# A change to a kernel

A Trainium2 kernel in Tile for eight cores. Each change is traced through the code before it is run; then its result is given, and at the end why.

## The inputs

From the reference program:

~~~python
D_MODEL = 1024
BATCH = 1
SEQ = 1024
DEPTH = 1
N_META = 16
CONF_DIM = D_MODEL
CONF_KERNEL = 31
SSM_EXPAND = 2
D_INNER = SSM_EXPAND * D_MODEL
SSM_HEADDIM = 64
SSM_HEADS = D_INNER // SSM_HEADDIM
SSM_GROUPS = 4
HEADS_PER_GROUP = SSM_HEADS // SSM_GROUPS
D_STATE = 128
SSM_CONV = 7
CHUNK = 128
META_PAD = CHUNK - N_META
XBC_DIM = D_INNER + 2 * SSM_GROUPS * D_STATE
D_FF = -(-8 * D_MODEL // (3 * 256)) * 256
IN_SPLITS = (CONF_DIM, CONF_DIM, D_INNER, D_INNER, SSM_GROUPS * D_STATE, SSM_GROUPS * D_STATE,
             SSM_HEADS, SSM_HEADS, D_MODEL, D_MODEL)
IN_DIM = sum(IN_SPLITS)
EPS = 1e-6
kernel_name = "gated_conformer_bissd_hybrid_block"
_first_inputs = setup_float32
_narrow_inputs = setup_float32
~~~

## The kernel

This version passes the check below. Lines that stand in the diff are not repeated here, as marked.

~~~python
import numpy as np
import ml_dtypes
from concourse import mybir
import concourse.bass as bass
from concourse.kernels.custom_comms import mesh
AF = mybir.ActivationFunctionType
OP = mybir.AluOpType
BF = mybir.dt.bfloat16
F32 = mybir.dt.float32
ALL = ("core_a", "core_b", "hbm")
G8 = [list(range(8))]
T = 1040
NEG = -1.0e30
def input_shard_spec():
    return {
        "conv_dw_w": (None, None, ALL),
        "conv_dw_b": (None, ALL),
        "dt_bias_f": (None, ALL),
        "dt_bias_b": (None, ALL),
# ... lines 20 to 25 stand in the diff
    q = np.arange(128)[None, :]
    tri = np.concatenate([(p <= q), (p >= q), (p > q), (p < q), np.ones((128, 128)), (p == q)], axis=1).astype(np.float32)
    ident = (p == q).astype(np.float32)
    maskf = np.where(p <= q, 0.0, NEG)
    maskb = np.where(p >= q, 0.0, NEG)
    r = np.arange(128)
    onesA = np.zeros((128, 4, 128), np.float32)
    for i in range(4):
        onesA[32 * i + 12:32 * i + 24, i, :] = 1.0
    blk = np.zeros((128, 4), np.float32)
    blk[r, r // 32] = 1.0
    ind = np.zeros((128, 4), np.float32)
    ind[r, r % 4] = 1.0
    bfc = np.concatenate([ident, maskf, maskb, np.ones((128, 128)), onesA.reshape(128, 512), blk, ind], axis=1)
    return tri, bfc.astype(ml_dtypes.bfloat16)
def kernel(tc, ins, outs):
    nc = tc.nc
    V, S, P, PE = nc.vector, nc.scalar, nc.gpsimd, nc.tensor
    tri_np, bfc_np = _consts()
    tri_d = nc.inline_tensor(tri_np, name="c_tri")
    bfc_d = nc.inline_tensor(bfc_np, name="c_bf")
    pid = nc.sync.partition_id()
    grp = pid // 2
    from contextlib import ExitStack
    with ExitStack() as es:
# ... lines 51 to 113 stand in the diff
        ones = bfc[:, 384:512]
        onesA = bfc[:, 512:1024].rearrange("p (i l) -> p i l", i=4)
# ... lines 116 to 260 stand in the diff
        a4 = adt.rearrange("p c (d h) -> p c d h", d=2)
        mm(cview[:, :, 0], tri[:, 0:128], a4[:, :, 0], True, True)
        mm(cview[:, :, 1], tri[:, 128:256], a4[:, :, 1], True, True)
# ... lines 264 to 280 stand in the diff
                sv = src[:, 0:8, :].rearrange("p c (d h) -> p c d h", d=2)
                V.tensor_copy(o, sv)
                if i < 2:
                    V.tensor_tensor(sv, sv, o, OP.subtract)
        split(VL, 0, Q2[:])
        split(VR, 12, cumv)
        tl, tr = ps(BF), ps(BF)
        for j in range(4):
            PE.transpose(tl[:, j * 128:(j + 1) * 128], VL[:, 2 * j:2 * j + 2].rearrange("p c d r -> p (c d r)"), ident)
            PE.transpose(tr[:, j * 128:(j + 1) * 128], VR[:, 2 * j:2 * j + 2].rearrange("p c d r -> p (c d r)"), ident)
        for j in range(4):
            V.tensor_tensor(L4[:, j], tl[:, j * 128:(j + 1) * 128].unsqueeze(1).to_broadcast([128, 4, 128]),
# ... lines 293 to 333 stand in the diff
            return Pst[:, c + 1, 256:512]
        def rec(E, src, c, d0):
            tmp_ = rtmp[d0]
            E.tensor_tensor(tmp_[:].rearrange("p (h q) -> p h q", h=4), src.rearrange("p (h q) -> p h q", h=4),
                            dec[:, c, 4 * d0:4 * d0 + 4].unsqueeze(2).to_broadcast([128, 4, 64]), OP.mult)
            o = Pst[:, c, 256 * d0:256 * d0 + 256]
            E.tensor_tensor(o, tmp_[:], o, OP.add)
        for c in range(7):
            rec(V, SF(c), c, 0)
# ... lines 343 to 348 stand in the diff
            g = ps()
            mm(g[:, 0:128], cv[:, 2, j0:j0 + 128], cv[:, 3, j0:j0 + 128], True, True)
            gs_ = gsm[c % 2]
            S.activation(gs_[:], g[:, 0:128], AF.Copy)
            j = c // 2
            for d0, e_, msk, cc in [(0, ef, maskf, cf), (1, eb, maskb, cb)]:
                i = (c % 2) * 2 + d0
                b = ps()
                R_ = R4[:, j].rearrange("p h l -> p (h l)")
                mm(b[:], ident, msk.unsqueeze(1).to_broadcast([128, 4, 128]), True, False)
                mm(b[:], L4[:, j, i], R_, False, True)
                S.activation(e_[:], b[:].rearrange("p (h l) -> p h l", h=4), AF.Exp)
                if d0 == 1 and c == 7:
                    continue
                b = ps()
                mm(b[:], onesA[:, i], R_, True, True)
                S.activation(cc[:], b[:].rearrange("p (h l) -> p h l", h=4), AF.Exp)
                V.tensor_tensor(cc[:], cc[:], cv[:, 3, j0:j0 + 128].unsqueeze(1).to_broadcast([128, 4, 128]), OP.mult)
            V.tensor_tensor(m_[:], ef[:], eb[:], OP.add)
            V.tensor_tensor(m2[:], m_[:], gs_[:].unsqueeze(1).to_broadcast([128, 4, 128]), OP.mult)
            if c % 4 == 0:
                ypb = [ps(), ps()]
            for pr in range(2):
                for step in range(3):
                    for hh in range(2):
                        h = 2 * pr + hh
                        o = ypb[pr][64 * hh:64 * hh + 64, (c % 4) * 128:(c % 4) * 128 + 128]
                        last = 2 if c < 7 else 1
                        if step == 0:
                            mm(o, xbt[:, c, 64 * h:64 * h + 64], m2[:, h], True, False)
                        elif step == 1:
                            mm(o, SF(c)[:, 64 * h:64 * h + 64], cf[:, h], False, last == 1)
                        elif c < 7:
# ... lines 382 to 433 stand in the diff
                dd = 4 * hf + dt4
# ... lines 435 to 461 stand in the diff
                dd = 4 * hf + dt4
                for k in range(16):
# ... lines 464 to 491 stand in the diff
            bg, bu = ps(), ps()
            for k in range(8):
# ... lines 494 to 505 stand in the diff
            for hf in range(2):
                mm(dn[hf][:], h1T[:, k], wd[:, k, 512 * hf:512 * hf + 512], k == 0, k == 21)
        for hf in range(2):
            V.tensor_tensor(h3[:, 512 * hf:512 * hf + 512], dn[hf][:], h2[:, 512 * hf:512 * hf + 512], OP.add)
# ... lines 510 to 518 stand in the diff
~~~

## The check

Each version is built for the chip and then run in the instruction-level simulator with its race detector on. The run must end, and the outputs must be finite and agree with the reference within bounds. A version can fail by a data race, a semaphore race, a deadlock, NaN or inf, wrong values, a read of memory that it has not written, or a refusal by the build. The simulator fills memory that was never written with NaN and refuses most reads of bytes that still belong to an earlier tile. Tile gives a tile its slot at its first write; tiles of one tag take their slots in the order in which the code first writes them, while other ready work may be reordered; a deadlock over slots is found when the kernel is built.

## Change 1, to the kernel above

~~~diff
--- before.py
+++ after.py
@@ -20,6 +20,7 @@
         "a_log_f": (None, ALL),
         "a_log_b": (None, ALL),
         "ssm_d": (None, ALL),
+        "ssm_norm_w": (None, ALL),
     }
 def _consts():
     p = np.arange(128)[:, None]
@@ -51,63 +52,79 @@
         W = es.enter_context(tc.sbuf_pool(name="W", bufs=1))
         X = es.enter_context(tc.sbuf_pool(name="X", bufs=1))
         PS = es.enter_context(tc.psum_pool(name="PS", bufs=8))
-        top = [0]
-        def A(name, shape, dt=BF, at=None):
-            n = int(np.prod(shape[1:])) * mybir.dt.size(dt)
-            n = (n + 63) // 64 * 64
-            if at is None:
-                at = top[0]
-                top[0] += n
-            return X.tile(list(shape), dt, name=name, tag=name, offset=at)
+        class Reg:
+            def __init__(self, pool, start, end):
+                self.pool, self.p, self.end, self.start = pool, start, end, start
+            def __call__(self, name, shape, dt=BF):
+                n = int(np.prod(shape[1:])) * mybir.dt.size(dt)
+                n = (n + 31) // 32 * 32
+                at = self.p
+                self.p += n
+                assert self.p <= self.end, (name, self.p, self.end)
+                return self.pool.tile(list(shape), dt, name=name, tag=name, offset=at)
         def ps(dt=F32):
             return PS.tile([128, 512 if dt == F32 else 1024], dt, name="b", tag="b")
         def mm(out, lhsT, rhs, start, stop):
             return PE.matmul(out, lhsT, rhs, start=start, stop=stop)
         wcs = W.tile([128, 24, 1024], BF, name="wcs", tag="wcs", offset=0)
-        wo = W.tile([128, 8, 1024], BF, name="wo", tag="wo", offset=49152)
-        hnT = A("hnT", [128, 8, T])
-        wA = A("wA", [128, 8, 1288])
-        dgs = A("dgs", [128, 28, 128])
-        th = A("th", [128, 1024])
-        assert top[0] >= 45056
-        xt0 = top[0]
-        top[0] += 6144
-        junk = A("junk", [128, 1024])
-        dg0 = top[0]
-        dgc = A("dgc", [128, 31, 128])
-        raw = A("raw", [128, 4, T + 6])
-        apad = A("apad", [128, T + 16])
-        cv = A("cv", [128, 4, T])
-        sz = A("sz", [128, 2, 1024])
-        xbt = A("xbt", [128, 9, 384])
-        assert top[0] >= 90112, top[0]
-        xt = [A(f"xt{i}", [128, 1024], at=dg0 + 7936 + 2048 * i) for i in range(9)]
-        bfc = A("bfc", [128, 1032])
-        vrow = A("vrow", [128, 128])
-        vec = A("vec", [128, 128], F32)
-        st = A("st", [128, 32], F32)
-        smalls = A("smalls", [128, 64], F32)
-        vT = A("vT", [128, 8, 2, 128])
-        aR = A("aR", [128, 8, 128])
-        gR = A("gR", [128, 8, 2, 128])
-        vR = A("vR", [128, 8, 2, 128])
-        lns = A("lns", [128, 6, 128], F32)
-        half = A("half", [128, 128], F32)
-        ov0 = top[0]
-        gT = A("gT", [128, 8, 2, 128])
-        aC = A("aC", [128, 1024])
-        tri = A("tri", [128, 768], F32)
-        VL = A("VL", [128, 8, 2, 32])
-        VR = A("VR", [128, 8, 2, 32])
-        L4 = A("L4", [128, 4, 4, 128])
-        R4 = A("R4", [128, 4, 4, 128])
-        Pst = A("Pst", [128, 9, 512])
-        rtmp = [A(f"rtmp{i}", [128, 256]) for i in range(2)]
-        xw = [A(f"xw{i}", [128, 2, 4, 64], at=dg0 + 12288 + 1024 * i) for i in range(2)]
-        gsm = [A(f"gsm{i}", [128, 128], at=dg0 + 15360 + 256 * i) for i in range(2)]
-        vtmp = A("vtmp", [128, 512], at=dg0 + 14336)
-        print("SBUF X bytes", top[0], ov0)
-        sm = [[A(f"sm{i}_{k}", [128, 4, 128], at=dg0 + 1024 * (6 * i + k)) for k in range(6)] for i in range(2)]
+        RW_ = Reg(W, 49152, 65536)
+        sm = [[RW_(f"sm{i}_{k}", [128, 4, 128]) for k in range(6)] for i in range(2)]
+        xw = [RW_(f"xw{i}", [128, 2, 4, 64]) for i in range(2)]
+        R0 = Reg(X, 0, 45056)
+        hn = R0("hn", [128, 8, 8, 128])
+        hm = R0("hm", [128, 8, 16])
+        wt = {}
+        for key, w in [("dt", 8), ("gg", 128), ("gv", 128), ("xs", 256), ("B", 128), ("C", 128), ("z", 256), ("gc", 128), ("gs", 128)]:
+            wt[key] = R0("w_" + key, [128, 8, w])
+        mine = R0("mine", [128, 8, 128])
+        xm = R0("xm", [128, 1024])
+        xsc = R0("xsc", [128, 1024])
+        R1 = Reg(X, 45056, 90112)
+        dgc = R1("dgc", [128, 31, 128])
+        dgs = R1("dgs", [128, 28, 128])
+        raw0 = R1.p
+        raw = R1("raw", [128, 4, T + 6])
+        raw1 = R1.p
+        apad = R1("apad", [128, T + 16])
+        cv = R1("cv", [128, 4, T])
+        sz = R1("sz", [128, 2, 1024])
+        xbt = R1("xbt", [128, 9, 384])
+        R2 = Reg(X, 90112, 147200)
+        bfc = R2("bfc", [128, 1032])
+        vrow0 = R2("vrow0", [128, 128])
+        vrow = R2("vrow", [128, 128])
+        vec0 = R2("vec0", [128, 8], F32)
+        vec = R2("vec", [128, 128], F32)
+        st = R2("st", [128, 16], F32)
+        smalls = R2("smalls", [128, 64], F32)
+        half = R2("half", [128, 8], F32)
+        dcol_bf = R2("dcol", [128, 2])
+        dtb_bf = R2("dtb", [128, 16])
+        D = [R2(f"D{i}", [128, 9, 8], F32) for i in range(8)]
+        dec = R2("dec", [128, 9, 8], F32)
+        wst = R2("wst", [128, 9, 8], F32)
+        Q2 = R2("Q2", [128, 9, 8], F32)
+        tri = R2("tri", [128, 768], F32)
+        xown = R2("xown", [128, 1024])
+        th0 = R2.p
+        th = R2("th", [128, 1024])
+        vt0 = R2.p
+        vT = R2("vT", [128, 8, 264])
+        vt1 = R2.p
+        vR = R2("vR", [128, 8, 264])
+        aR = R2("aR", [128, 8, 128])
+        gR = R2("gR", [128, 8, 2, 128])
+        mc = R2("mc", [128, 8, 128])
+        lns = R2("lns", [128, 4, 128], F32)
+        gt0 = R2.p
+        VL = R2("VL", [128, 8, 2, 32])
+        VR = R2("VR", [128, 8, 2, 32])
+        R2.p = gt0 + 4096
+        ssd0 = R2.p
+        L4 = R2("L4", [128, 4, 4, 128])
+        R4 = R2("R4", [128, 4, 4, 128])
+        Pst = R2("Pst", [128, 9, 512])
+        ssd1 = R2.p
         ident = bfc[:, 0:128]
         maskf = bfc[:, 128:256]
         maskb = bfc[:, 256:384]
@@ -116,145 +133,137 @@
         blk = bfc[:, 1024:1028]
         ind = bfc[:, 1028:1032]
         x = ins["x"][0]
-        nc.sync.dma_start(out=bfc[:], in_=bfc_d[:, :])
         win = ins["w_in"][0].rearrange("(k p) n -> p k n", p=128)
-        NT = 9
-        xtiles = {}
-        def load_x(c):
-            t = xt[c]
-            if c == 8:
-                nc.sync.dma_start(out=t[0:16], in_=ins["meta_tokens"][:, :])
-            else:
-                nc.sync.dma_start(out=t[:], in_=x[c * 128:(c + 1) * 128, :])
-            return t
-        V.memset(smalls[:, 0:1], -0.5)
-        order = [8, 0, 1, 2, 3, 4, 5, 6, 7]
-        xts = [load_x(c) for c in order]
+        nc.sync.dma_start(out=xown[:], in_=x[bass.ds(pid * 128, 128), :])
+        nc.scalar.dma_start(out=vrow0[0:8, :], in_=ins["norm_mix"][0].rearrange("(r c) -> r c", c=128))
+        nc.scalar.dma_start(out=bfc[:], in_=bfc_d[:, :])
+        nc.sync.dma_start(out=xm[0:16], in_=ins["meta_tokens"][:, :])
+        def wl(key, o, w, off):
+            nc.sync.dma_start(out=wt[key][:, :, o:o + w], in_=win[:, :, bass.ds(off, w)])
+        wl("gg", 0, 128, pid * 128 + 1024)
+        wl("gv", 0, 128, pid * 128)
+        wl("dt", 0, 4, pid * 4 + 7168)
+        wl("dt", 4, 4, pid * 4 + 7200)
+        wl("xs", 0, 256, pid * 256 + 4096)
+        wl("B", 0, 128, grp * 128 + 6144)
+        wl("C", 0, 128, grp * 128 + 6656)
+        wl("z", 0, 256, pid * 256 + 2048)
+        wl("gc", 0, 128, pid * 128 + 7232)
+        wl("gs", 0, 128, pid * 128 + 8256)
+        nc.sync.dma_start(out=wcs[:, 0:8], in_=ins["conv_out_w"][0].rearrange("(k p) n -> p k n", p=128))
+        nc.sync.dma_start(out=wcs[:, 8:24], in_=ins["ssm_out_w"][0].rearrange("(k p) n -> p k n", p=128))
+        V.memset(half[:], -0.5)
         V.memset(vrow[:], 0.0)
-        V.memset(smalls[:, 0:1], -0.5)
+        def norm_t(t, n, dst, i):
+            ss, rr, r2 = st[:, i:i + 1], st[:, 2 + i:3 + i], st[:, 4 + i:5 + i]
+            S.activation(th[:n], t[:n], AF.Square, accum_out=ss[:n])
+            V.tensor_scalar(rr[:n], ss[:n], 1.0 / 1024, 1e-6, OP.mult, OP.add)
+            P.tensor_tensor(r2[:n], rr[:n], half[:n, 0:1], OP.pow)
+            V.tensor_scalar(xsc[:n], t[:n], r2[:n], None, OP.mult)
+            pp = ps(BF)
+            for k in range(8):
+                PE.transpose(pp[:, k * 128:k * 128 + n], xsc[:n, k * 128:(k + 1) * 128], ident[:n, :n])
+            V.tensor_tensor(dst, pp[:].rearrange("p (k t) -> p k t", k=8)[:, :, :n],
+                            vec0[:].unsqueeze(2).to_broadcast([128, 8, n]), OP.mult)
+        pt = ps(BF)
+        PE.transpose(pt[:, 0:8], vrow0[0:8, :], ident[0:8, 0:8])
+        V.tensor_copy(vec0[:], pt[:, 0:8])
+        norm_t(xown, 128, mine[:], 0)
+        mesh.tile_mesh_allgather_device(tc, hn[:].rearrange("p r k t -> p r (k t)"), mine[:].rearrange("p k t -> p (k t)"),
+                                        "R p f -> S p R f", replica_groups=G8)
+        norm_t(xm, 16, hm[:], 1)
         rows = 0
         RW = {}
-        def vload(eng, keys, src, n, view=None):
+        def vload(keys, src, n):
             nonlocal rows
-            dst = vrow[rows:rows + n, :]
-            eng.dma_start(out=dst, in_=src)
+            nc.scalar.dma_start(out=vrow[rows:rows + n, :], in_=src)
             for k_, r_ in keys:
                 RW[k_] = rows + r_
             rows += n
         sreg = nc.scalar.partition_id()
         sg2 = sreg // 2
-        Q = nc.scalar
         sw = ins["ssm_conv_w"][0]
         sbias = ins["ssm_conv_b"][0:1, :]
-        vload(Q, [("nm", 0)], ins["norm_mix"][0].rearrange("(r c) -> r c", c=128), 8)
-        vload(Q, [("dww", 0)], ins["conv_dw_w"][0], 31)
-        vload(Q, [("sw0", 0)], sw[:, bass.ds(sreg * 256, 128)], 7)
-        vload(Q, [("sw1", 0)], sw[:, bass.ds(sreg * 256 + 128, 128)], 7)
-        vload(Q, [("sw2", 0)], sw[:, bass.ds(sg2 * 128 + 2048, 128)], 7)
-        vload(Q, [("sw3", 0)], sw[:, bass.ds(sg2 * 128 + 2560, 128)], 7)
-        vload(Q, [("sb0", 0), ("sb1", 1)], sbias[0, bass.ds(sreg * 256, 256)].rearrange("(r c) -> r c", c=128), 2)
-        vload(Q, [("sb2", 0)], sbias[:, bass.ds(sg2 * 128 + 2048, 128)], 1)
-        vload(Q, [("sb3", 0)], sbias[:, bass.ds(sg2 * 128 + 2560, 128)], 1)
-        vload(Q, [("dwb", 0)], ins["conv_dw_b"][:, :], 1)
-        vload(Q, [("nf", 0)], ins["norm_ffn"][0].rearrange("(r c) -> r c", c=128), 8)
-        vload(Q, [("lg", 0)], ins["conv_ln_g"][0].rearrange("(r c) -> r c", c=128), 8)
-        vload(Q, [("lb", 0)], ins["conv_ln_b"][0].rearrange("(r c) -> r c", c=128), 8)
-        vload(Q, [("nw", 0)], ins["ssm_norm_w"][0].rearrange("(r c) -> r c", c=128), 16)
+        vload([("dww", 0)], ins["conv_dw_w"][0], 31)
+        vload([("sw0", 0)], sw[:, bass.ds(sreg * 256, 128)], 7)
+        vload([("sw1", 0)], sw[:, bass.ds(sreg * 256 + 128, 128)], 7)
+        vload([("sw2", 0)], sw[:, bass.ds(sg2 * 128 + 2048, 128)], 7)
+        vload([("sw3", 0)], sw[:, bass.ds(sg2 * 128 + 2560, 128)], 7)
+        vload([("sb0", 0), ("sb1", 1)], sbias[0, bass.ds(sreg * 256, 256)].rearrange("(r c) -> r c", c=128), 2)
+        vload([("sb2", 0)], sbias[:, bass.ds(sg2 * 128 + 2048, 128)], 1)
+        vload([("sb3", 0)], sbias[:, bass.ds(sg2 * 128 + 2560, 128)], 1)
+        vload([("dwb", 0)], ins["conv_dw_b"][:, :], 1)
+        vload([("nf", 0)], ins["norm_ffn"][0].rearrange("(r c) -> r c", c=128), 8)
+        vload([("lg", 0)], ins["conv_ln_g"][0].rearrange("(r c) -> r c", c=128), 8)
+        vload([("lb", 0)], ins["conv_ln_b"][0].rearrange("(r c) -> r c", c=128), 8)
+        vload([("nw", 0)], ins["ssm_norm_w"][0].rearrange("(r c) -> r c", c=128), 2)
         assert rows <= 128
-        pg = nc.gpsimd.partition_id()
-        dcol_bf = A("dcol", [128, 2])
-        dtb_bf = A("dtb", [128, 16])
         for i, k in enumerate(["dt_bias_f", "dt_bias_b", "a_log_f", "a_log_b"]):
-            nc.gpsimd.dma_start(out=dtb_bf[:, 4 * i:4 * i + 4], in_=ins[k][0:1, :].to_broadcast([128, 4]))
-        nc.gpsimd.dma_start(out=tri[:], in_=tri_d[:, :])
+            nc.scalar.dma_start(out=dtb_bf[:, 4 * i:4 * i + 4], in_=ins[k][0:1, :].to_broadcast([128, 4]))
+        nc.scalar.dma_start(out=tri[:], in_=tri_d[:, :])
         sd = ins["ssm_d"][:, :]
         for h in range(4):
-            nc.gpsimd.dma_start(out=dcol_bf[64 * (h % 2):64 * (h % 2) + 64, h // 2:h // 2 + 1],
+            nc.scalar.dma_start(out=dcol_bf[64 * (h % 2):64 * (h % 2) + 64, h // 2:h // 2 + 1],
                                 in_=sd[0:1, h:h + 1].to_broadcast([64, 1]))
-        OFF = dict(gv=0, gg=128, xs=256, B=512, C=640, z=768, gc=1024, gs=1152, dt=1280)
-        def wl(o, w, off):
-            nc.sync.dma_start(out=wA[:, :, o:o + w], in_=win[:, :, bass.ds(off, w)])
-        wl(OFF["gg"], 128, pid * 128 + 1024)
-        wl(OFF["gv"], 128, pid * 128)
-        wl(OFF["xs"], 256, pid * 256 + 4096)
-        wl(OFF["B"], 128, grp * 128 + 6144)
-        wl(OFF["C"], 128, grp * 128 + 6656)
-        wl(OFF["dt"], 4, pid * 4 + 7168)
-        wl(OFF["dt"] + 4, 4, pid * 4 + 7200)
-        wl(OFF["z"], 256, pid * 256 + 2048)
-        wl(OFF["gc"], 128, pid * 128 + 7232)
-        wl(OFF["gs"], 128, pid * 128 + 8256)
-        nc.sync.dma_start(out=wcs[:, 0:8], in_=ins["conv_out_w"][0].rearrange("(k p) n -> p k n", p=128))
-        nc.sync.dma_start(out=wcs[:, 8:24], in_=ins["ssm_out_w"][0].rearrange("(k p) n -> p k n", p=128))
-        nc.sync.dma_start(out=wo[:], in_=ins["w_o"][0].rearrange("(k p) n -> p k n", p=128))
         pt = ps(BF)
         PE.transpose(pt[:, 0:128], vrow[:], ident)
         V.tensor_copy(vec[:], pt[:, 0:128])
         def vc(key, j=0):
             return vec[:, RW[key] + j:RW[key] + j + 1]
-        for i, c in enumerate(order):
-            t = xts[i]
-            n = 16 if c == 8 else 128
-            ss, rr, r2 = st[:, i:i + 1], st[:, 9 + i:10 + i], st[:, 18 + i:19 + i]
-            S.activation(junk[:n], t[:n], AF.Square, accum_out=ss[:n])
-            V.tensor_scalar(rr[:n], ss[:n], 1.0 / 1024, 1e-6, OP.mult, OP.add)
-            P.tensor_tensor(r2[:n], rr[:n], smalls[:n, 0:1], OP.pow)
-            V.tensor_scalar(t[:n], t[:n], r2[:n], None, OP.mult)
-            pp = ps(BF)
-            for k in range(8):
-                PE.transpose(pp[:, k * 128:k * 128 + n], t[:n, k * 128:(k + 1) * 128], ident[:n, :n])
-            j0 = 0 if c == 8 else 16 + c * 128
-            V.tensor_tensor(hnT[:, :, j0:j0 + n], pp[:].rearrange("p (k t) -> p k t", k=8)[:, :, :n],
-                            vec[:, RW["nm"]:RW["nm"] + 8].unsqueeze(2).to_broadcast([128, 8, n]), OP.mult)
-        SEG = [(16, 512), (528, 512)]
-        def proj(o, meta):
-            outp = []
-            segs = SEG + ([(0, 16)] if meta else [])
-            for (s, n) in segs:
-                b = ps()
-                for k in range(8):
-                    mm(b[:, :n], wA[:, k, o:o + 128], hnT[:, k, s:s + n], k == 0, k == 7)
-                outp.append((b, s, n))
-            return outp
         for k in range(31):
-            e = V if k % 2 else P
-            e.tensor_scalar(dgc[:, k], ident, vc("dww", k), 0.5, OP.mult, OP.mult)
+            V.tensor_scalar(dgc[:, k], ident, vc("dww", k), 0.5, OP.mult, OP.mult)
         for i in range(4):
             for k in range(7):
-                e = V if k % 2 else P
-                e.tensor_scalar(dgs[:, i * 7 + k], ident, vc(f"sw{i}", k), None, OP.mult)
+                V.tensor_scalar(dgs[:, i * 7 + k], ident, vc(f"sw{i}", k), None, OP.mult)
         P.memset(apad[:, T:T + 16], 0.0)
         P.memset(raw[:, :, 0:3], 0.0)
         P.memset(raw[:, :, T + 3:T + 6], 0.0)
-        for (bg, s, n), (bv, _, _) in zip(proj(OFF["gg"], True), proj(OFF["gv"], True)):
+        dr, ab, dtt, lnd, adt, cumv, sufv, tmp = [z_[:] for z_ in D]
+        P.memset(dr, -60.0)
+        P.memset(vT[:, :, 256:264], 0.0)
+        P.memset(VL[:], 0.0)
+        P.memset(VR[:], 0.0)
+        P.memset(VL[:, :, :, 12:24], 1.0)
+        P.memset(VR[:, :, :, 0:12], 1.0)
+        nega = smalls[:, 32:40]
+        S.activation(nega, dtb_bf[:, 8:16], AF.Exp)
+        V.tensor_scalar(nega, nega, -1.0, None, OP.mult)
+        SEG = [(16, 512), (528, 512)]
+        def proj(w, meta):
+            outp = []
+            for (s, n) in SEG + ([(0, 16)] if meta else []):
+                b = ps()
+                for k in range(8):
+                    r_ = hn[:, (s - 16) // 128:(s - 16) // 128 + 4, k, :] if n == 512 else hm[:, k, :]
+                    o_ = b[:].rearrange("p (r t) -> p r t", r=4) if n == 512 else b[:, :16]
+                    mm(o_, w[:, k, :], r_, k == 0, k == 7)
+                outp.append((b, s, n))
+            return outp
+        dps = ps()
+        for c in range(9):
+            n = 128 if c < 8 else 16
+            for k in range(8):
+                mm(dps[:n, c * 8:c * 8 + 8], hn[:, c, k, :] if c < 8 else hm[:, k, :], wt["dt"][:, k, :], k == 0, k == 7)
+        V.tensor_tensor(D[0][:, 0:8, :], dps[:, 0:64].rearrange("p (c e) -> p c e", c=8),
+                        dtb_bf[:, 0:8].unsqueeze(1).to_broadcast([128, 8, 8]), OP.add)
+        V.tensor_tensor(D[0][:16, 8, :], dps[:16, 64:72], dtb_bf[:16, 0:8], OP.add)
+        V.scalar_tensor_tensor(ab, dr, -1.0, dr, OP.mult, OP.min)
+        for (bg, s, n), (bv, _, _) in zip(proj(wt["gg"], True), proj(wt["gv"], True)):
             tt = th[:, (s - 16) % 1024:(s - 16) % 1024 + n] if n == 512 else smalls[:, 16:32]
             S.activation(tt, bg[:, :n], AF.Tanh, scale=0.5)
             V.scalar_tensor_tensor(apad[:, s:s + n], tt, 1.0, bv[:, :n], OP.add, OP.mult)
-        for i, o in enumerate([OFF["xs"], OFF["xs"] + 128, OFF["B"], OFF["C"]]):
-            for (b, s, n) in proj(o, True):
-                S.activation(raw[:, i, 3 + s:3 + s + n], b[:, :n], AF.Copy)
-        dps = ps()
-        for c in range(9):
-            n = 128 if c < 8 else 16
-            j0 = 16 + c * 128 if c < 8 else 0
-            for k in range(8):
-                mm(dps[:n, c * 8:c * 8 + 8], hnT[:, k, j0:j0 + n], wA[:, k, 1280:1288], k == 0, k == 7)
-        D = [A(f"D{i}", [128, 9, 8], F32) for i in range(8)]
-        dr, ab, dtt, lnd, adt, cumv, sufv, tmp = [z_[:] for z_ in D]
-        P.memset(dr, -60.0)
-        V.tensor_tensor(D[0][:, 0:8, :], dps[:, 0:64].rearrange("p (c e) -> p c e", c=8),
-                        dtb_bf[:, 0:8].unsqueeze(1).to_broadcast([128, 8, 8]), OP.add)
-        V.tensor_tensor(D[0][:16, 8, :], dps[:16, 64:72], dtb_bf[:16, 0:8], OP.add)
-        nega = smalls[:, 32:40]
-        S.activation(nega, dtb_bf[:, 8:16], AF.Exp)
-        V.tensor_scalar(nega, nega, -1.0, None, OP.mult)
-        V.scalar_tensor_tensor(ab, dr, -1.0, dr, OP.mult, OP.min)
         S.activation(ab, ab, AF.Exp)
         S.activation(ab, ab, AF.Ln, bias=1.0)
         V.scalar_tensor_tensor(dtt, dr, 0.0, ab, OP.max, OP.add)
         V.tensor_scalar(tmp, dtt, 1e-18, None, OP.max)
         S.activation(lnd, tmp, AF.Ln)
         V.tensor_tensor(adt, dtt, nega.unsqueeze(1).to_broadcast([128, 9, 8]), OP.mult)
+        for i, w in enumerate([wt["xs"][:, :, 0:128], wt["xs"][:, :, 128:256], wt["B"], wt["C"]]):
+            for q, (b, s, n) in enumerate(proj(w, True)):
+                if q == 0:
+                    S.activation(raw[:, i, 3 + s:3 + s + n], b[:, :n], AF.Copy)
+                else:
+                    V.tensor_copy(raw[:, i, 3 + s:3 + s + n], b[:, :n])
         cps = ps()
         cview = cps[:, 0:72].rearrange("p (c d h) -> p c d h", c=9, d=2)
         sview = cps[:, 72:144].rearrange("p (c d h) -> p c d h", c=9, d=2)
@@ -264,17 +273,19 @@
         mm(sview[:, :, 0], tri[:, 256:384], a4[:, :, 0], True, True)
         mm(sview[:, :, 1], tri[:, 384:512], a4[:, :, 1], True, True)
         mm(cps[:, 144:216], tri[:, 512:640], adt.rearrange("p c e -> p (c e)"), True, True)
-        dec = A("dec", [128, 9, 8], F32)
-        wst = A("wst", [128, 9, 8], F32)
         V.tensor_copy(cumv, cps[:, 0:72].rearrange("p (c e) -> p c e", c=9))
         V.tensor_tensor(sufv, cps[:, 72:144].rearrange("p (c e) -> p c e", c=9), lnd, OP.add)
-        Qv = lnd
-        P.memset(VL[:], 0.0)
-        P.memset(VR[:], 0.0)
-        P.memset(VL[:, :, :, 12:24], 1.0)
-        P.memset(VR[:, :, :, 0:12], 1.0)
-        Q2 = A("Q2", [128, 9, 8], F32)
         V.tensor_tensor(Q2[:], lnd, cumv, OP.subtract)
+        S.activation(dec[:], cps[:, 144:216].rearrange("p (c e) -> p c e", c=9), AF.Exp)
+        S.activation(wst[:], sufv, AF.Exp)
+        aC = X.tile([128, 1024], BF, name="aC", tag="aC", offset=th0)
+        for hf in range(2):
+            b = ps()
+            for k in range(31):
+                o = 512 * hf + 1 + k
+                mm(b[:], dgc[:, k], apad[:, o:o + 512], k == 0, k == 30)
+            S.activation(aC[:, 512 * hf:512 * hf + 512], b[:], AF.Identity, bias=vc("dwb"))
+        mesh.tile_mesh_alltoall_device(tc, aR[:], aC[:].rearrange("p (s t) -> p s t", s=8), replica_groups=G8)
         def split(dst, off, src):
             for i in range(3):
                 o = dst[:, :, :, off + 4 * i:off + 4 * i + 4]
@@ -293,41 +304,79 @@
                             blk.unsqueeze(2).to_broadcast([128, 4, 128]), OP.mult)
             V.tensor_tensor(R4[:, j], tr[:, j * 128:(j + 1) * 128].unsqueeze(1).to_broadcast([128, 4, 128]),
                             ind.unsqueeze(2).to_broadcast([128, 4, 128]), OP.mult)
-        for hf in range(2):
-            b = ps()
-            for k in range(31):
-                o = 512 * hf + 1 + k
-                mm(b[:], dgc[:, k], apad[:, o:o + 512], k == 0, k == 30)
-            S.activation(aC[:, 512 * hf:512 * hf + 512], b[:], AF.Identity, bias=vc("dwb"))
-        mesh.tile_mesh_alltoall_device(tc, aR[:], aC[:].rearrange("p (s t) -> p s t", s=8), replica_groups=G8)
-        for j in range(2):
-            for (b, s, n) in proj(OFF["z"] + 128 * j, False):
-                S.activation(sz[:, j, s - 16:s - 16 + n], b[:, :n], AF.Silu)
         for i in range(4):
             for (s, n) in SEG + ([(0, 16)] if i < 3 else []):
                 b = ps()
                 for k in range(7):
                     mm(b[:, :n], dgs[:, i * 7 + k], raw[:, i, s + k:s + k + n], k == 0, k == 6)
                 S.activation(cv[:, i, s:s + n], b[:, :n], AF.Silu, bias=vc(f"sb{i}"))
-        for gi, o in enumerate([OFF["gc"], OFF["gs"]]):
-            for hf, (b, s, n) in enumerate(proj(o, False)):
-                S.activation(gT[:, 4 * hf:4 * hf + 4, gi, :], b[:].rearrange("p (a b) -> p a b", a=4), AF.Tanh, scale=0.5)
-        mesh.tile_mesh_alltoall_device(tc, gR[:].rearrange("p s g t -> p s (g t)"), gT[:].rearrange("p s g t -> p s (g t)"), replica_groups=G8)
-        S.activation(dec[:], cps[:, 144:216].rearrange("p (c e) -> p c e", c=9), AF.Exp)
-        S.activation(wst[:], sufv, AF.Exp)
-        for c in [8, 0, 1, 2, 3, 4, 5, 6, 7]:
+        chunks = [8, 0, 1, 2, 3, 4, 5, 6, 7]
+        def state1(c):
             n = 128 if c < 8 else 16
             j0 = 16 + c * 128 if c < 8 else 0
             b = ps(BF)
             for i in range(3):
                 PE.transpose(b[:n, i * 128:(i + 1) * 128], cv[:, i, j0:j0 + n], ident)
-            S.activation(xbt[:n, c, :], b[:n, 0:384], AF.Copy)
+            V.tensor_copy(xbt[:n, c, :], b[:n, 0:384])
             w_ = xw[c % 2]
             P.tensor_tensor(w_[:n], xbt[:n, c, 0:256].rearrange("p (h q) -> p h q", h=4).unsqueeze(1).to_broadcast([n, 2, 4, 64]),
                             wst[:n, c, :].rearrange("p (d h) -> p d h", d=2).unsqueeze(3).to_broadcast([n, 2, 4, 64]), OP.mult)
+        def state2(c):
+            n = 128 if c < 8 else 16
             b2 = ps()
-            mm(b2[:], xbt[:n, c, 256:384], w_[:n].rearrange("p d h q -> p (d h q)"), True, True)
+            mm(b2[:], xbt[:n, c, 256:384], xw[c % 2][:n].rearrange("p d h q -> p (d h q)"), True, True)
             S.activation(Pst[:, c, :], b2[:], AF.Copy)
+        gT = X.tile([128, 8, 2, 128], BF, name="gT", tag="gT", offset=gt0)
+        def z_unit(j, q):
+            s = SEG[q][0]
+            b = ps()
+            for k in range(8):
+                mm(b[:].rearrange("p (r t) -> p r t", r=4), wt["z"][:, k, 128 * j:128 * j + 128], hn[:, 4 * q:4 * q + 4, k, :], k == 0, k == 7)
+            S.activation(sz[:, j, s - 16:s - 16 + 512], b[:], AF.Silu)
+        def g_unit(gi, q):
+            b = ps()
+            for k in range(8):
+                mm(b[:].rearrange("p (r t) -> p r t", r=4), wt[["gc", "gs"][gi]][:, k, :], hn[:, 4 * q:4 * q + 4, k, :], k == 0, k == 7)
+            S.activation(gT[:, 4 * q:4 * q + 4, gi, :], b[:].rearrange("p (a b) -> p a b", a=4), AF.Tanh, scale=0.5)
+        units = [lambda: g_unit(0, 0), lambda: g_unit(0, 1), lambda: g_unit(1, 0), lambda: g_unit(1, 1),
+                 lambda: z_unit(0, 0), lambda: z_unit(0, 1), lambda: z_unit(1, 0), lambda: z_unit(1, 1), lambda: None]
+        for i, c in enumerate(chunks):
+            state1(c)
+            units[i]()
+            state2(c)
+            if i == 3:
+                mesh.tile_mesh_alltoall_device(tc, gR[:].rearrange("p s g t -> p s (g t)"), gT[:].rearrange("p s g t -> p s (g t)"), replica_groups=G8)
+        wg = X.tile([128, 8, 2816], BF, name="wg", tag="wg", offset=0)
+        nc.sync.dma_start(out=wg[:], in_=ins["w_gate"][0].rearrange("(k p) n -> p k n", p=128))
+        RR = Reg(X, raw0, raw1)
+        ln = RR("ln", [128, 8, 128])
+        sq = RR("sq", [128, 8, 128])
+        aN = RR("aN", [128, 8, 128])
+        RD = Reg(X, 45056, 45056 + 7936)
+        gsm = [RD(f"gsm{i}", [128, 128]) for i in range(2)]
+        vtmp = [RD(f"vtmp{i}", [128, 512]) for i in range(2)]
+        vsq = RD("vsq", [128, 2, 512])
+        rtmp = [RD(f"rtmp{i}", [128, 256]) for i in range(2)]
+        V.tensor_tensor(sq[:], aR[:], aR[:], OP.mult)
+        b = ps()
+        for k in range(8):
+            mm(b[:, 0:1], aR[:, k], ones[:, 0:1], k == 0, k == 7)
+        for k in range(8):
+            mm(b[:, 1:2], sq[:, k], ones[:, 0:1], k == 0, k == 7)
+        sc = lns[:, 0, 0:16]
+        V.tensor_scalar(sc[:, 0:2], b[:, 0:2], 1.0 / 1024, None, OP.mult)
+        V.tensor_tensor(sc[:, 2:3], sc[:, 0:1], sc[:, 0:1], OP.mult)
+        V.scalar_tensor_tensor(sc[:, 3:4], sc[:, 1:2], 1e-6, sc[:, 2:3], OP.add, OP.subtract)
+        P.tensor_tensor(sc[:, 4:5], sc[:, 3:4], half[:, 0:1], OP.pow)
+        identf = tri[:, 640:768]
+        V.tensor_scalar(lns[:, 1], identf, sc[:, 0:1], None, OP.mult)
+        V.tensor_scalar(lns[:, 2], identf, sc[:, 4:5], None, OP.mult)
+        b = ps()
+        mm(b[:, 0:256], tri[:, 512:640], lns[:, 1:3].rearrange("p a t -> p (a t)"), True, True)
+        V.tensor_tensor(ln[:], aR[:], b[:, 0:128].unsqueeze(1).to_broadcast([128, 8, 128]), OP.subtract)
+        V.tensor_tensor(ln[:], ln[:], b[:, 128:256].unsqueeze(1).to_broadcast([128, 8, 128]), OP.mult)
+        for k in range(8):
+            S.activation(aN[:, k], ln[:, k], AF.Silu, scale=vc("lg", k), bias=vc("lb", k))
         def SF(c):
             return Pst[:, 8 if c == 0 else c - 1, 0:256]
         def SB_(c):
@@ -343,6 +392,7 @@
         for c in range(6, 0, -1):
             rec(P, SB_(c), c, 1)
         ypb = None
+        ssb = ps()
         for c in range(8):
             j0 = 16 + c * 128
             ef, eb, m_, m2, cf, cb = sm[c % 2]
@@ -382,52 +432,18 @@
                             mm(o, SB_(c)[:, 64 * h:64 * h + 64], cb[:, h], False, True)
             if c % 4 == 3:
                 q0 = (c // 4) * 512
+                s0 = 4 * (c // 4)
                 for pr in range(2):
-                    V.scalar_tensor_tensor(vtmp[:], cv[:, pr, 16 + q0:16 + q0 + 512], dcol_bf[:, pr:pr + 1], ypb[pr][:], OP.mult, OP.add)
-                    V.tensor_tensor(vT[:, 4 * (c // 4):4 * (c // 4) + 4, pr, :], vtmp[:].rearrange("p (s t) -> p s t", s=4),
-                                    sz[:, pr, q0:q0 + 512].rearrange("p (s t) -> p s t", s=4), OP.mult)
-        mesh.tile_mesh_alltoall_device(tc, vR[:].rearrange("p s g t -> p s (g t)"), vT[:].rearrange("p s g t -> p s (g t)"), replica_groups=G8)
-        wg = A("wg", [128, 8, 2816], at=0)
-        wd = W.tile([128, 22, 1024], BF, name="wd", tag="wd", offset=0)
-        nc.sync.dma_start(out=wg[:], in_=ins["w_gate"][0].rearrange("(k p) n -> p k n", p=128))
-        BASE = [ov0]
-        def B(name, shape, dt=BF):
-            n = int(np.prod(shape[1:])) * mybir.dt.size(dt)
-            n = (n + 63) // 64 * 64
-            at = BASE[0]
-            BASE[0] += n
-            assert at + n <= 146000, (name, at, n)
-            return X.tile(list(shape), dt, name=name, tag=name, offset=at)
-        xo = B("xo", [128, 1024])
-        nfb = B("nfb", [128, 1024])
-        h2 = B("h2", [128, 1024], F32)
-        nc.gpsimd.dma_start(out=xo[:], in_=x[bass.ds(pg * 128, 128), :])
-        nc.gpsimd.dma_start(out=nfb[:], in_=ins["norm_final"][:].unsqueeze(0).to_broadcast([128, 1024]))
-        ln = A("ln", [128, 8, 128], at=xt0)
-        sq = A("sq", [128, 8, 128], at=xt0 + 2048)
-        V.memset(half[:], -0.5)
-        aN = A("aN", [128, 8, 128], at=xt0 + 4096)
-        V.tensor_tensor(sq[:], aR[:], aR[:], OP.mult)
-        b = ps()
-        for k in range(8):
-            mm(b[:, 0:1], aR[:, k], ones[:, 0:1], k == 0, k == 7)
-        for k in range(8):
-            mm(b[:, 1:2], sq[:, k], ones[:, 0:1], k == 0, k == 7)
-        sc = lns[:, 0, 0:16]
-        V.tensor_scalar(sc[:, 0:2], b[:, 0:2], 1.0 / 1024, None, OP.mult)
-        V.tensor_tensor(sc[:, 2:3], sc[:, 0:1], sc[:, 0:1], OP.mult)
-        V.scalar_tensor_tensor(sc[:, 3:4], sc[:, 1:2], 1e-6, sc[:, 2:3], OP.add, OP.subtract)
-        P.tensor_tensor(sc[:, 4:5], sc[:, 3:4], half[:, 0:1], OP.pow)
-        identf = tri[:, 640:768]
-        V.tensor_scalar(lns[:, 1], identf, sc[:, 0:1], None, OP.mult)
-        V.tensor_scalar(lns[:, 2], identf, sc[:, 4:5], None, OP.mult)
-        b = ps()
-        mm(b[:, 0:256], tri[:, 512:640], lns[:, 1:3].rearrange("p a t -> p (a t)"), True, True)
-        V.tensor_tensor(ln[:], aR[:], b[:, 0:128].unsqueeze(1).to_broadcast([128, 8, 128]), OP.subtract)
-        V.tensor_tensor(ln[:], ln[:], b[:, 128:256].unsqueeze(1).to_broadcast([128, 8, 128]), OP.mult)
-        for k in range(8):
-            S.activation(aN[:, k], ln[:, k], AF.Silu, scale=vc("lg", k), bias=vc("lb", k))
-        mc = A("mc", [128, 8, 128], at=xt0 + 6144)
+                    V.scalar_tensor_tensor(vtmp[pr][:], cv[:, pr, 16 + q0:16 + q0 + 512], dcol_bf[:, pr:pr + 1], ypb[pr][:], OP.mult, OP.add)
+                    V.tensor_tensor(vtmp[pr][:], vtmp[pr][:], sz[:, pr, q0:q0 + 512], OP.mult)
+                    S.activation(vsq[:, pr], vtmp[pr][:], AF.Square)
+                    V.tensor_scalar(vT[:, s0:s0 + 4, 128 * pr:128 * pr + 128], vtmp[pr][:].rearrange("p (s t) -> p s t", s=4), vc("nw", pr), None, OP.mult)
+                for s in range(4):
+                    for pr in range(2):
+                        mm(ssb[:, s0 + s:s0 + s + 1], vsq[:, pr, 128 * s:128 * s + 128], ones[:, 0:1], pr == 0, pr == 1)
+                V.tensor_copy(vT[:, s0:s0 + 4, 256], ssb[:, s0:s0 + 4])
+                V.tensor_tensor(vT[:, s0:s0 + 4, 257], ssb[:, s0:s0 + 4], vT[:, s0:s0 + 4, 256], OP.subtract)
+        mesh.tile_mesh_alltoall_device(tc, vR[:], vT[:], replica_groups=G8)
         for hf in range(2):
             b = ps()
             for dt4 in range(4):
@@ -435,27 +451,37 @@
                 for k in range(8):
                     mm(b[:, dt4 * 128:dt4 * 128 + 128], wcs[:, k, dd * 128:dd * 128 + 128], aN[:, k], k == 0, k == 7)
             V.scalar_tensor_tensor(mc[:, 4 * hf:4 * hf + 4], gR[:, 4 * hf:4 * hf + 4, 0, :], 1.0, b[:].rearrange("p (s t) -> p s t", s=4), OP.add, OP.mult)
-        wu = A("wu", [128, 8, 2816], at=45056)
+        wo = W.tile([128, 8, 1024], BF, name="wo", tag="wo", offset=49152)
+        wu = X.tile([128, 8, 2816], BF, name="wu", tag="wu", offset=45056)
+        nc.sync.dma_start(out=wo[:], in_=ins["w_o"][0].rearrange("(k p) n -> p k n", p=128))
         nc.sync.dma_start(out=wu[:], in_=ins["w_up"][0].rearrange("(k p) n -> p k n", p=128))
-        sv = B("sv", [128, 8, 2, 128])
-        vN = B("vN", [128, 8, 2, 128])
-        V.tensor_tensor(sv[:], vR[:], vR[:], OP.mult)
-        b = ps()
-        for g in range(4):
-            for q in range(4):
-                mm(b[:, g:g + 1], sv[:, 2 * g + q // 2, q % 2], ones[:, 0:1], q == 0, q == 3)
-        sg4 = B("sg4", [128, 8], F32)
-        V.tensor_scalar(sg4[:, 0:4], b[:, 0:4], 1.0 / 512, 1e-6, OP.mult, OP.add)
-        P.tensor_tensor(sg4[:, 4:8], sg4[:, 0:4], half[:, 0:4], OP.pow)
-        rsd = B("rsd", [128, 4, 128])
-        for g in range(4):
-            V.tensor_scalar(rsd[:, g], ident, sg4[:, 4 + g:5 + g], None, OP.mult)
+        RB = Reg(X, ssd0, ssd1)
+        RV = Reg(X, vt0, vt1)
+        RG = Reg(X, gt0, gt0 + 4096)
+        nfb = RB("nfb", [128, 1024])
+        h2 = RB("h2", [128, 1024], F32)
+        vN = RB("vN", [128, 8, 2, 128])
+        mT = RB("mT", [128, 8, 128])
+        hb = RB("hb", [128, 1024])
+        hT = RB("hT", [128, 8, 128])
+        hj = X.tile([128, 1024], BF, name="hj", tag="hj", offset=th0)
+        sg = [RG(f"sg{i}", [128, 512]) for i in range(2)]
+        fin = RG("fin", [128, 1024])
+        rsd = RV("rsd", [128, 4, 128])
+        rsb = RV("rsb", [128, 4, 128])
+        sg4 = RV("sg4", [128, 16], F32)
+        s2 = RV("s2", [128, 8], F32)
+        nc.sync.dma_start(out=nfb[:], in_=ins["norm_final"][:].unsqueeze(0).to_broadcast([128, 1024]))
+        V.tensor_reduce(sg4[:, 0:4], vR[:, :, 256:258].rearrange("p (g r) e -> p g r e", g=4), mybir.AxisListType.XY, OP.add)
+        V.tensor_scalar(sg4[:, 4:8], sg4[:, 0:4], 1.0 / 512, 1e-6, OP.mult, OP.add)
+        P.tensor_tensor(sg4[:, 8:12], sg4[:, 4:8], half[:, 0:4], OP.pow)
+        V.tensor_tensor(rsd[:], ident.unsqueeze(1).to_broadcast([128, 4, 128]), sg4[:, 8:12].unsqueeze(2).to_broadcast([128, 4, 128]), OP.mult)
         rb = ps()
         mm(rb[:], ones, rsd[:].rearrange("p g t -> p (g t)"), True, True)
-        rsg = rb[:].rearrange("p (g t) -> p g t", g=4)
-        for k in range(16):
-            V.scalar_tensor_tensor(vN[:, k // 2, k % 2], vR[:, k // 2, k % 2], vc("nw", k), rsg[:, k // 4], OP.mult, OP.mult)
-        mT = B("mT", [128, 8, 128])
+        S.activation(rsb[:], rb[:].rearrange("p (g t) -> p g t", g=4), AF.Copy)
+        for g in range(4):
+            V.tensor_tensor(vN[:, 2 * g:2 * g + 2], vR[:, 2 * g:2 * g + 2, 0:256].rearrange("p r (a t) -> p r a t", a=2),
+                            rsb[:, g].unsqueeze(1).unsqueeze(1).to_broadcast([128, 2, 2, 128]), OP.mult)
         for hf in range(2):
             b = ps()
             for dt4 in range(4):
@@ -464,28 +490,31 @@
                     mm(b[:, dt4 * 128:dt4 * 128 + 128], wcs[:, 8 + k, dd * 128:dd * 128 + 128], vN[:, k // 2, k % 2], k == 0, k == 15)
             V.scalar_tensor_tensor(mT[:, 4 * hf:4 * hf + 4], gR[:, 4 * hf:4 * hf + 4, 1, :], 1.0, b[:].rearrange("p (s t) -> p s t", s=4), OP.add, OP.mult)
             V.tensor_tensor(mT[:, 4 * hf:4 * hf + 4], mT[:, 4 * hf:4 * hf + 4], mc[:, 4 * hf:4 * hf + 4], OP.add)
+        wd = W.tile([128, 22, 1024], BF, name="wd", tag="wd", offset=0)
         nc.sync.dma_start(out=wd[:], in_=ins["w_down"][0].rearrange("(k p) n -> p k n", p=128))
         for hf in range(2):
             b = ps()
             for k in range(8):
                 mm(b[:], mT[:, k], wo[:, k, 512 * hf:512 * hf + 512], k == 0, k == 7)
-            V.scalar_tensor_tensor(h2[:, 512 * hf:512 * hf + 512], b[:], 0.5, xo[:, 512 * hf:512 * hf + 512], OP.mult, OP.add)
-        s2 = B("s2", [128, 8], F32)
-        hj = B("hj", [128, 1024])
-        hb = B("hb", [128, 1024])
-        hT = B("hT", [128, 8, 128])
+            V.scalar_tensor_tensor(h2[:, 512 * hf:512 * hf + 512], b[:], 0.5, xown[:, 512 * hf:512 * hf + 512], OP.mult, OP.add)
+            S.activation(hb[:, 512 * hf:512 * hf + 512], h2[:, 512 * hf:512 * hf + 512], AF.Copy)
+            pp = ps(BF)
+            for k in range(4):
+                PE.transpose(pp[:, k * 128:(k + 1) * 128], hb[:, 512 * hf + k * 128:512 * hf + (k + 1) * 128], ident)
+            V.tensor_tensor(hT[:, 4 * hf:4 * hf + 4], pp[:, 0:512].rearrange("p (k t) -> p k t", k=4),
+                            vec[:, RW["nf"] + 4 * hf:RW["nf"] + 4 * hf + 4].unsqueeze(2).to_broadcast([128, 4, 128]), OP.mult)
         S.activation(hj[:], h2[:], AF.Square, accum_out=s2[:, 0:1])
         V.tensor_scalar(s2[:, 1:2], s2[:, 0:1], 1.0 / 1024, 1e-6, OP.mult, OP.add)
         P.tensor_tensor(s2[:, 2:3], s2[:, 1:2], half[:, 0:1], OP.pow)
-        V.tensor_scalar(hb[:], h2[:], s2[:, 2:3], None, OP.mult)
-        pp = ps(BF)
-        for k in range(8):
-            PE.transpose(pp[:, k * 128:(k + 1) * 128], hb[:, k * 128:(k + 1) * 128], ident)
-        V.tensor_tensor(hT[:], pp[:].rearrange("p (k t) -> p k t", k=8),
-                        vec[:, RW["nf"]:RW["nf"] + 8].unsqueeze(2).to_broadcast([128, 8, 128]), OP.mult)
         h1 = W.tile([128, 2816], BF, name="h1", tag="h1", offset=49152)
-        sg = [B(f"sg{i}", [128, 512]) for i in range(2)]
         h1T = W.tile([128, 22, 128], BF, name="h1T", tag="h1T", offset=49152 + 5632)
+        def ffn_t(nb):
+            o = nb * 512
+            n = 512 if nb < 5 else 256
+            pp = ps(BF)
+            for q in range(n // 128):
+                PE.transpose(pp[:, q * 128:(q + 1) * 128], h1[:, o + q * 128:o + (q + 1) * 128], ident)
+            S.activation(h1T[:, 4 * nb:4 * nb + n // 128], pp[:, :n].rearrange("p (a t) -> p a t", t=128), AF.Copy)
         for nb in range(6):
             o = nb * 512
             n = 512 if nb < 5 else 256
@@ -494,12 +523,11 @@
                 mm(bg[:, :n], hT[:, k], wg[:, k, o:o + n], k == 0, k == 7)
             for k in range(8):
                 mm(bu[:, :n], hT[:, k], wu[:, k, o:o + n], k == 0, k == 7)
-            S.activation(sg[nb % 2][:, :n], bg[:, :n], AF.Silu)
-            V.tensor_tensor(h1[:, o:o + n], bu[:, :n], sg[nb % 2][:, :n], OP.mult)
-            pp = ps(BF)
-            for q in range(n // 128):
-                PE.transpose(pp[:, q * 128:(q + 1) * 128], h1[:, o + q * 128:o + (q + 1) * 128], ident)
-            S.activation(h1T[:, 4 * nb:4 * nb + n // 128], pp[:, :n].rearrange("p (a t) -> p a t", t=128), AF.Copy)
+            S.activation(sg[nb % 2][:, :n], bg[:, :n], AF.Silu, scale=s2[:, 2:3])
+            V.scalar_tensor_tensor(h1[:, o:o + n], bu[:, :n], s2[:, 2:3], sg[nb % 2][:, :n], OP.mult, OP.mult)
+            if nb:
+                ffn_t(nb - 1)
+        ffn_t(5)
         h3 = W.tile([128, 1024], F32, name="h3", tag="h3", offset=49152 + 11264)
         dn = [ps(), ps()]
         for k in range(22):
@@ -510,9 +538,7 @@
         S.activation(hj[:], h3[:], AF.Square, accum_out=s2[:, 3:4])
         V.tensor_scalar(s2[:, 4:5], s2[:, 3:4], 1.0 / 1024, 1e-6, OP.mult, OP.add)
         P.tensor_tensor(s2[:, 5:6], s2[:, 4:5], half[:, 0:1], OP.pow)
-        fin = B("fin", [128, 1024])
         V.scalar_tensor_tensor(fin[:], h3[:], s2[:, 5:6], nfb[:], OP.mult, OP.mult)
-        allo = A("allo", [128, 8, 1024], at=0)
+        allo = X.tile([128, 8, 1024], BF, name="allo", tag="allo", offset=0)
         mesh.tile_mesh_allgather_device(tc, allo[:], fin[:], "R p f -> S p R f", replica_groups=G8)
         nc.sync.dma_start(out=outs[0][0].rearrange("(r p) f -> p r f", p=128), in_=allo[:])
-        print("SBUF X bytes total", top[0], BASE[0])
~~~

### Trace

1. Hunks in order, without judgement.
- Spec: `ssm_norm_w` becomes sharded over `ALL`.
- Layout: `A(...)` gives way to `Reg`, with regions in X (R0, R1, R2) and W (`sm`, `xw` at 49152).
- Front: each core normalises its own 128 rows into `mine`; an all-gather fills `hn`; meta goes to `hm`; small loads move from gpsimd to scalar.
- Projections read `hn`/`hm`; dt moves first; some copies move to V.
- The conv and its all-to-all move ahead of `split`; gates and z interleave with the states; LN precedes the scan.
- y loop: weight and squares are applied before the exchange; `vT`/`vR` grow to 264 columns; `ssb` is a new PSUM tile.
- Tail: `wo` loads late; the group norm uses the extra columns; the FFN takes its norm as a per-token scale; transposes lag one block.

2. Space, in bytes. R0: `hn` 16384, `hm` 256, weights 1288 columns × 16 = 20608, `mine`, `xm`, `xsc` 6144; total 43392 of 45056. R1: 7936+7168+8384+2112+8320+4096+6912 = 44928, which is 128 below its assert. R2: up to `lns` 32576, then 4096 for VL/VR/gT, 8192 for L4/R4, 9216 for Pst = 54080 of 57088, ending at 144192. W ends at 65536. The sum is 209728 against about 208 KiB. The old X ended near 146944, so the total shrinks. It fits.

3. Overlays: does each later tile follow the last use of what it covers?
- RD: 512+2048+2048+1024 = 5632 inside the 7936 of `dgc`, last read by the 31-tap matmuls before `aC` leaves.
- RR: 6144 inside `raw`'s 8384, last read by the 7-tap conv.
- `aC` on `th`: the last `th` read is the `apad` line above it. `hj` comes after the `aC` exchange.
- `gT` on VL/VR: the transposes into `tl`, `tr` come earlier in the code.
- RB: 2048+4096+4096+2048+2048+2048 = 16384 of 17408. RV: 2144 of 4224, after the `vT` exchange. RG: exactly 4096.
- `wg` at 0 covers R0, and its DMA follows the last z unit. `wu` covers R1, including `aN`, and follows the `mc` loop. `wo` covers `sm`/`xw`, after the y loop. `wd` on `wcs` follows the last `wcs` matmul; `h1`, `h1T`, `h3` (ending at 64512) follow the `wo` reads.
Could the sync queue cycle? In the code its last loads stand in the order `wg`, `wo`, `wu`, `nfb`, `wd`, and each waits only on work written earlier in the code. No cycle is formed.

4. Front end. `vrow0[0:8]` is loaded, transposed with `ident[0:8, 0:8]` to 8 columns, then copied to `vec0`. `norm_t` with i=0 uses st columns 0, 2, 4; with i=1 it uses 1, 3, 5. For n=16 only `pp[..., :n]` is read, and exactly those columns are transposed. `half` is memset before the `pow`. The gather output `p r (k t)` is [128,8,1024] and its input [128,1024], the shapes of the final gather. `smalls[:, 0:1]` loses its memset; its former reader now uses `half`.

5. Projections. s=16 gives `hn` blocks 0..3, s=528 blocks 4..7, and meta uses `hm[:, k, :]`; rhs [128,4,128] matches the viewed output. dt: c=0 and c=7 use `hn[:, c, k, :]`, c=8 uses `hm` with 16 output rows. `P.memset(dr, -60.0)` precedes both adds, so rows 16..127 of block 8 are defined. PSUM at the gate pair: six tiles plus at most `dps`, seven of eight. `cps` is now read out before the convolution. Closed.

6. State loop. The order is 8,0,1,...,7. c=8 and c=0 share `xw[0]`; state2(8) reads it before state1(0) in the code, and Tile tracks the reuse. `g_unit` at i=0..3 covers gi 0/1 and q 0/1, all of `gT`, before the exchange at i==3. The last unit returns None. z units fill all four parts of `sz` before c=3 of the y loop.

7. Does `ssb` break PSUM accumulation or slots? At c=3, s0=0: columns 0..3, each a `start` matmul on pr=0 followed at once by pr=1. The Trainium skill (PSUM) says `first_mm` clears the written-bits of the bank but not its data. No unfinished group is open, so earlier columns keep their sums; c=7 adds columns 4..7. Its slot is taken at c=3; with two `ypb` tiles five remain for `g` and `b`. V reads one PSUM operand per instruction: `ssb` with SBUF `vT[..., 256]`. Closed.

8. Do the sums reach the right token? lhsT `vsq[:, pr, 128*s:...]` is channels by tokens, so output partitions are tokens of block s. Column 256 holds the bf16 sum and 257 its remainder; columns 256:264 were memset, so all 264 sent are written. At the destination `vR[:, r, 256:258]` holds this core's tokens from source r. The view `p (g r) e`, reduced over XY, adds two sources of 256 channels, matching `1.0 / 512`. Squares are taken before `vc("nw", pr)` is applied, as the old `sv` was. The shard is 256 values, two rows, in the core order `ssm_d` uses. Vector rows total 90.

9. Normalisation. `rsd` is a diagonal per g; the ones matmul spreads it over partitions; `vN` multiplies [128,2,2,128] with `rsb[:, g]`. The `vR` view drops the extra columns by slicing before the split. Three free dimensions already occur in the passing `xw` product. The reduce output is fp32.

10. FFN. `hT` lacks the row factor. Gate output rows are tokens, so `scale=s2[:, 2:3]` gives Silu(r·g), and the V line gives r·u·sg. That is algebraically the former result, with `nf` still on `hT`. `ffn_t(nb - 1)` runs for 0..4 and `ffn_t(5)` writes `h1T[:, 20:22]`; all 22 blocks exist before `dn`. `xown` holds rows pid*128 and nothing covers it.

11. Are the moved DMAs legal on scalar? The Trainium skill (DMA) allows a cast only from GpSimd. `tri` is fp32 to fp32. `dtb_bf`, `dcol_bf` and `nfb` now load through hardware queues into bf16; `x` and the conv weights already loaded into bf16 that way. The dtypes of `dt_bias_*`, `a_log_*`, `ssm_d` and `norm_final` are not printed, so a cast cannot be ruled out, though uniform bf16 inputs fit. The mesh helper's body is not printed either; the 528-byte rows and the second gather rest on it.

12. Weighing: no certain fault was found. The riskiest new access is the pair of sum columns in `vT`, closed by `V.memset`-like filling through `P.memset(vT[:, :, 256:264], 0.0)` and the two V writes before the exchange. Residual risk lies in the helper and the cast question. The forecast is a pass.

Verdict before the run: it passes the check (chance of passing: 80 in 100).

### Result

The version passed the check.

## Why change 1 passed

A near version read memory that it had not written, or went out of bounds:

~~~text
concourse.bass_interp.WorkerFailure: Worker process crashed during simulation: 3 (exit code 1), 5 (exit code 1)
Worker 3 raised RuntimeError: Attempt to read data for sbuf tensor vT_165 (id: 66) accessed memory that's partially uninitialized
(The other workers' errors are in this exception's `raised`, and on stderr.)
~~~

From that version to this one:

~~~diff
--- before.py
+++ after.py
@@ -221,4 +221,5 @@
         dr, ab, dtt, lnd, adt, cumv, sufv, tmp = [z_[:] for z_ in D]
         P.memset(dr, -60.0)
+        P.memset(vT[:, :, 256:264], 0.0)
         P.memset(VL[:], 0.0)
         P.memset(VR[:], 0.0)
~~~

The change widens each of the eight blocks of `vT` from 256 columns to 264, and the exchange `mesh.tile_mesh_alltoall_device(tc, vR[:], vT[:], replica_groups=G8)` takes the whole tile as its source. The y loop fills less than that. The `vc("nw", pr)` lines write columns 0 to 255 in two halves. `V.tensor_copy(vT[:, s0:s0 + 4, 256], ...)` and the subtraction into `vT[:, s0:s0 + 4, 257]` write two more. With s0 = 0 and then 4, all eight blocks get columns 0 to 257. Columns 258 to 263, six per block and 48 elements per partition, have one writer only: `P.memset(vT[:, :, 256:264], 0.0)`.

The near version differs by that line alone, and its message says a read of `vT_165` met memory "partially uninitialized". The message does not name the reading instruction; it is likely the exchange's read of its source, since no other printed line reads those columns of `vT`. The rule comes from the message and the check's text: a read of never written memory like this one is refused, even of padding.

No printed line uses the received columns 258 to 263: the norm takes `vR[:, :, 256:258]` and the product `0:256`. On a chip the missing fill would therefore likely leave the result alone; not run.

The trace in hindsight. The forecast was right, and step 8 decided it: "columns 256:264 were memset, so all 264 sent are written". Step 12 ranks the sum columns as the riskiest, yet columns 256 and 257 also have V writers; only the six columns after them rest on the memset.



The sums of step 2 (43392, 44928, 54080, 209728), the overlays of step 3 and the 90 rows of step 8 recount the same.

Step 11 rested on the unprinted mesh helper and on a guess about input dtypes. The pass settles both for this check: the 528-byte rows and the second gather work in the simulator, and the loads moved to the hardware queues were not refused.

To carry over. When a tile sent whole through an exchange is padded, count the columns its writers cover against the columns sent, and find a writer for the padding even if the receiver never uses it.
